# A change to a kernel

A Trainium2 kernel in raw Bass. Each change is traced through the code before it is run; then its result is given, and at the end why.

## The inputs

From the reference program:

~~~python
D_MODEL = 1024
BATCH = 1
SEQ = 1024
DEPTH = 2
N_META = 16
CHUNK = 64
NORM_EPS = 1e-6
GLA_HEADS = 4
GLA_DK = D_MODEL // (2 * GLA_HEADS)
GLA_DV = D_MODEL // GLA_HEADS
GLA_GATE_RANK = 16
GLA_GATE_NORMALIZER = 16.0
GLA_QK = GLA_HEADS * GLA_DK
GLA_V = GLA_HEADS * GLA_DV
GLA_IN = 2 * GLA_QK + 2 * GLA_V + GLA_GATE_RANK
GDN_HEADS = 8
GDN_DK = D_MODEL // GDN_HEADS
GDN_DV = 2 * GDN_DK
GDN_QK = GDN_HEADS * GDN_DK
GDN_V = GDN_HEADS * GDN_DV
GDN_IN = 2 * GDN_QK + 2 * GDN_V + 2 * GDN_HEADS
CONV_WIDTH = 4
N_GLA = (DEPTH + 1) // 2
N_GDN = DEPTH // 2
kernel_name = 'hybrid_gla_gdn_meta'
_drawn_inputs = setup_inputs
def setup_inputs(seed: int = 0) -> dict:
    key = jax.random.key(seed)
    ks = jax.random.split(key, 20)
    f32 = jnp.float32
    def nrm(k, shape, scale):
        return jax.random.normal(k, shape, f32) * scale
    x = nrm(ks[0], (BATCH, SEQ, D_MODEL), 1.0)
    meta_tokens = nrm(ks[1], (N_META, D_MODEL), 1.0)
    gla_norm = 1.0 + nrm(ks[2], (N_GLA, D_MODEL), 0.02)
    gla_w_in = nrm(ks[3], (N_GLA, D_MODEL, GLA_IN), D_MODEL ** -0.5)
    gla_w_gk = nrm(ks[4], (N_GLA, GLA_GATE_RANK, GLA_QK), GLA_GATE_RANK ** -0.5)
    gla_b_gk = nrm(ks[5], (N_GLA, GLA_QK), 0.02)
    gla_head_norm = 1.0 + nrm(ks[6], (N_GLA, GLA_DV), 0.02)
    gla_w_out = nrm(ks[7], (N_GLA, GLA_V, D_MODEL), GLA_V ** -0.5)
    gdn_norm = 1.0 + nrm(ks[8], (N_GDN, D_MODEL), 0.02)
    gdn_w_in = nrm(ks[9], (N_GDN, D_MODEL, GDN_IN), D_MODEL ** -0.5)
    gdn_conv_w = nrm(ks[10], (N_GDN, CONV_WIDTH, 2 * GDN_QK + GDN_V), CONV_WIDTH ** -0.5)
    a_init = jax.random.uniform(ks[11], (N_GDN, GDN_HEADS), f32, 1.0, 16.0)
    gdn_a_log = jnp.log(a_init)
    dt = jnp.exp(jax.random.uniform(ks[12], (N_GDN, GDN_HEADS), f32, math.log(1e-3), math.log(1e-1)))
    gdn_dt_bias = dt + jnp.log(-jnp.expm1(-dt))
    gdn_head_norm = 1.0 + nrm(ks[13], (N_GDN, GDN_DV), 0.02)
    gdn_w_out = nrm(ks[14], (N_GDN, GDN_V, D_MODEL), GDN_V ** -0.5)
    final_norm = 1.0 + nrm(ks[15], (D_MODEL,), 0.02)
    return {'x': x, 'meta_tokens': meta_tokens,
            'gla_norm': gla_norm, 'gla_w_in': gla_w_in, 'gla_w_gk': gla_w_gk, 'gla_b_gk': gla_b_gk,
            'gla_head_norm': gla_head_norm, 'gla_w_out': gla_w_out,
            'gdn_norm': gdn_norm, 'gdn_w_in': gdn_w_in, 'gdn_conv_w': gdn_conv_w, 'gdn_a_log': gdn_a_log,
            'gdn_dt_bias': gdn_dt_bias, 'gdn_head_norm': gdn_head_norm, 'gdn_w_out': gdn_w_out,
            'final_norm': final_norm}
def setup_inputs(seed=0):
    import zlib
    import numpy as np
    out = dict(_drawn_inputs(seed))
    spreads = {}
    factors = {'gla_b_gk': 8.0,
     'gla_head_norm': 4.598,
     'gdn_norm': 4.056,
     'gdn_head_norm': 5.749,
     'final_norm': 2.866}
    for name, (base, spread) in spreads.items():
        noise = np.random.default_rng([zlib.crc32(name.encode()), seed]).standard_normal(out[name].shape)
        drawn = base * np.exp(spread * noise) if base else spread * noise
        out[name] = jnp.asarray(drawn.astype(out[name].dtype))
    for name, factor in factors.items():
        out[name] = (out[name] * factor).astype(out[name].dtype)
    return out
~~~

## The kernel

This version passes the check below. Parts that the changes do not touch are left out, as marked.

~~~python
from contextlib import ExitStack
import math
import numpy as np
import concourse.bass as bass
from concourse import mybir
from concourse.alu_op_type import AluOpType as ALU
F32 = mybir.dt.float32
F32R = mybir.dt.float32r
I32 = mybir.dt.int32
ACT = mybir.ActivationFunctionType
AX = mybir.AxisListType
P = 128
# ... lines 13 to 23 left out
GH, GDK, GDV = 4, 128, 256
GRANK = 16
GQK, GV = GH * GDK, GH * GDV
NH, NDK, NDV = 8, 128, 256
NQK, NV = NH * NDK, NH * NDV
HP = NH // 2
# ... lines 30 to 52 left out
def wait(eng, sem, value):
    if isinstance(value, int) and value <= 0:
        return
    eng.wait_ge(sem, value)
# ... lines 57 to 67 left out
def gla_in(S, T, A, banks, x, meta, norm_w, w_in, w_gk, b_gk, head_norm):
# ... lines 69 to 80 left out
    if True:
# ... lines 82 to 98 left out
        before, behind = (room_b.take([P, GH, NC2]) for n in range(2))
# ... lines 100 to 690 left out
        def tensor(pe, B):
# ... lines 692 to 717 left out
            def meta_tokens(g):
                pe.wait_ge(S("ai_sx"), 2)
                wait(pe, S("ai_meta_sum"), g - 1)
                for kt in range(KT):
                    pe.matmul(meta_bank(g)[0:48, :], gw[:, kt, :], piece_of(hi, kt), start=(kt == 0), stop=False, skip_group_check=True)
                    mm = pe.matmul(meta_bank(g)[0:NMETA, :], gw[:, kt, 0:NMETA], piece_of(lo, kt), start=False, stop=(kt == KT - 1),
                                   skip_group_check=True)
# ... lines 725 to 773 left out
            def gate_low():
                pe.wait_ge(S("ai_gwlo"), 1)
                pe.wait_ge(S("ai_lo"), 2 * NT)
                for kt in range(KT):
                    for m_, w_, h_ in ((48, gw, T.hn_hi), (GRANK, gw, T.hn_lo)):
                        for b, (s, m) in enumerate(SPANS):
                            mm = pe.matmul(bank[4 + b][0:m_, 0:m], w_[:, kt, 0:m_], h_[:, kt, PAD + s:PAD + s + m],
                                           start=(kt == 0 and m_ == 48), stop=(kt == KT - 1 and m_ == GRANK), skip_group_check=True)
# ... lines 782 to 895 left out
def gla_scan(S, T, A, H, bank, F, w_out, x, meta, next_norm):
    B = Tensors()
    if True:
# ... lines 899 to 911 left out
        St = mid.take([P, GH, GDV])
# ... lines 913 to 1011 left out
        def tensor(pe, only_first=False):
# ... lines 1013 to 1034 left out
            def scan(s, has2):
# ... lines 1036 to 1043 left out
                for h in range(GH):
                    mm = pe.matmul(pO[:, h, :], qk[s.j][:, h, 2, :], St[:, h, :], start=(h % 2 == 0), stop=False,
                              skip_group_check=True)
# ... lines 1047 to 1051 left out
                for h in range(GH):
                    mm = pe.matmul(pO[:, h, :], at[:, h, :], v[s.j][:, h, :], start=False, stop=True,
                                   skip_group_check=True)
# ... lines 1055 to 1057 left out
            def first_scan():
# ... lines 1059 to 1065 left out
                for h in range(GH):
                    mm = pe.matmul(pO[:, h, :], at[:, h, :], v[0][:, h, :], start=(h % 2 == 0), stop=True,
                                   skip_group_check=True)
# ... lines 1069 to 1140 left out
        def vector(dve, part="rest"):
# ... lines 1142 to 1146 left out
            def update(s):
# ... lines 1148 to 1151 left out
                for h in range(GH):
                    dve.scalar_tensor_tensor(St[:, h, :], St[:, h, :], decs[:, h, 0:1],
# ... lines 1154 to 1212 left out
            def first():
# ... lines 1214 to 1216 left out
                for h in range(GH):
                    dve.tensor_copy(St[:, h, :], pU[:, h, :]).then_inc(S("as_su"), 1)
# ... lines 1219 to 1377 left out
def invert(dve, sem, flat, stride, size, ct, tt, tmp, fine=False):
    step = 0
    s = 2
    while 2 * s <= size:
        A, X, Cb, _ = blocks(flat, stride, size, s)
        pairs = size // (2 * s)
        np_ = flat.shape[0]
        if s <= 8:
            form = [np_, pairs, s, s]
            n = pairs * s * s
# ... lines 1388 to 1419 left out
        else:
            for m in range(pairs):
# ... lines 1422 to 1427 left out
            for m in range(pairs):
# ... lines 1429 to 1442 left out
            for m in range(pairs):
# ... lines 1444 to 1538 left out
def gdn_in(S, E, T, A, H, bank, w_in):
# ... lines 1540 to 1547 left out
    if True:
# ... lines 1549 to 1639 left out
        def sync(sp, ahead):
# ... lines 1641 to 1726 left out
            def store_decays():
# ... lines 1728 to 1736 left out
                for p in range(2):
                    for hp in range(HP):
                        h = 2 * hp + value_half(hp, p)
                        sp.dma_start(T.kd2m[p * C:p * C + NMETA, hp:hp + 1],
# ... lines 1741 to 2316 left out
def value_half(hp, p):
    return p if hp < HP // 2 else 1 - p
# ... lines 2319 to 2322 left out
def gdn_scan(S, T, A, bank, F, w_out, head_norm, out_norm, out):
    KO = NV // P
    R = [slice(0, C), slice(C, P)]
# ... lines 2326 to 2328 left out
    if True:
        ahead, behind = A.row(0), A.row(0)
        kq = [ahead.take([P, NH, 2, C]) for n in range(2)]
        ek = ahead.take([P, NH, 2, C])
        v = ahead.take([P, HP, NDV])
        um = ahead.take([P, HP, NMETA])
        hnw = ahead.take([P, KO])
        ss = ahead.take([P, HP])
# ... lines 2337 to 2342 left out
        og = [behind.take([P, HP, NDV]) for n in range(2)]
# ... lines 2344 to 2348 left out
        St = behind.take([P, NH, NDV])
        last_hi = A.at(St_at, [P, KO, P], F32R)
        last_lo = [A.at(n, [P, KO // 2, P], F32R) for n in (kq_at, ek_at)]
        vn = behind.take([P, HP, NDV])
        ua = [behind.take([P, HP, 2, C]) for n in range(2)]
        kt = [behind.take([P, HP, NDK]) for n in range(2)]
# ... lines 2355 to 2390 left out
        pK, pQ = (bank[:, 2 * p:2 * p + 2, :].rearrange("p a (b v) -> p (a b) v", v=NDV) for p in range(2))
# ... lines 2392 to 2400 left out
        def sync_ahead(sp):
            for m in range(2):
                sp.dma_start(kq[m][:, :, :, :], T.gdn_kq[m]).then_inc(S(f"ns_in_kq{m}"), 16)
            sp.dma_start(ek[:, :, :, :].rearrange("q h w x -> q (h w x)"),
                         bc(T.gdn_ek[0:1].rearrange("c h x -> c (h x)"), [P, NH * 2 * C])).then_inc(S("ns_in_ek"), 16)
            tokens(sp, v, T.gdn_v, NMETA, C, R, S("ns_in_v"))
            sp.dma_start(hnw[:, :], head_norm).then_inc(S("ns_in_hnw"), 16)
        def sync(sp):
            def load_kq(m):
                wait(sp, S("ns_x"), 2 * (m - 1))
                sp.dma_start(kq[m % 2][:, :, :, :], T.gdn_kq[m]).then_inc(S(f"ns_in_kq{m % 2}"), 16)
# ... lines 2412 to 2415 left out
            def load_ua(m):
# ... lines 2417 to 2419 left out
                for p in range(2):
# ... lines 2421 to 2424 left out
                    sp.dma_start(ua[m % 2][R[p], 0:2, :, :].rearrange("j h w x -> j h (w x)"), src[p, :, 0:2])\
                      .then_inc(S(f"ns_in_ua{m % 2}"), 16)
                    sp.dma_start(ua[m % 2][R[p], 2:4, 0, :], src[p, :, 2:4, 0:C]).then_inc(S(f"ns_in_ua{m % 2}"), 16)
                    sp.dma_start(ua[m % 2][R[p], 2:4, 1, :], src[1 - p, :, 2:4, C:2 * C])\
# ... lines 2429 to 2433 left out
            def load_kt(m):
                wait(sp, S("ns_ds"), 2 * (m - 1))
                keys(kt[m % 2], NMETA + m * C, C, R, S(f"ns_in_kt{m % 2}"))
            def load_v(m):
                wait(sp, S("ns_v"), m)
                tokens(sp, v, T.gdn_v, NMETA + m * C, C, R, S("ns_in_v"))
# ... lines 2440 to 2504 left out
            for n in range(2):
                sp.wait_ge(S(("ni_zhi", "ni_zlo")[n]), KT * F.tiles // TT + 4)
            load_rows(0, 1)
            sp.wait_ge(S("ni_ua_out"), F.ua_all)
            F.z_stored(sp, F.tiles)
            for m in range(2):
                tokens(sp, og[m], T.gdn_z, m * C, C, R[::-1], S(f"ns_in_z{m}"))
            load_ua(1)
            load_v(1)
            sp.wait_ge(S("ni_zdone"), F.tiles + 2)
            load_rows(2, 3)
            for m in range(NCH):
                chunk(m)
            next_h(TT - 3)
            store_out(TT - 2)
            t = TT - 1
            for half in range(2):
                c = slice(half * 512, half * 512 + 512)
                sp.wait_ge(S("ns_final"), t + half + 1)
                sp.dma_start(out[t * P:(t + 1) * P, c], h[t % 2][:, c]).then_inc(S(f"ns_out{t % 2}"), 16)
            for j in range(2):
                sp.wait_ge(S(f"ns_out{j}"), 16 * (TT // 2 + j))
        def tensor(pe):
            def pairs():
                for hp in range(HP):
                    for p in range(2):
                        yield hp, p, value_half(hp, p)
            def quarters():
                for hp in (0, 2, 1, 3):
                    for p in range(2):
                        yield hp, p, value_half(hp, p)
            def out_project(t):
                n = 3 * KO
                if t < TT - 1:
                    wait(pe, S("ns_yd"), 2 * t)
                if t == 0:
                    pe.wait_ge(S("ni_zev"), F.tiles + TT)
                for halves in ((0,), (1,)) if t == TT - 1 else ((0, 1),):
                    for kk in range(KO):
                        whi, wlo = w_row(kk)
                        if halves[0] == 0 and kk % 8 == 0:
                            pe.wait_ge(S("ns_otlo"), 4 * t + 3 + kk // 8)
                        if t == 0:
                            pe.wait_ge(S("ns_whi"), kk + 1)
                            lo_made(pe, kk)
                        o_hi, o_lo = (part[:, kk % 8, :] for part in transposed(t, kk // 8))
                        for e, (o, w_) in enumerate(((o_hi, whi), (o_hi, wlo), (o_lo, whi))):
                            i = 3 * kk + e
                            for half in halves:
                                mm = pe.matmul(pY(t, half).rearrange("p (a b) -> p a b", b=P), o,
                                               w_[:, 4 * half:4 * half + 4, :], start=(i == 0), stop=(i == n - 1))
                                if i == n - 1:
                                    mm.then_inc(S("ns_y"), 1)
                                yield
            def outputs(m):
                pe.wait_ge(S("ns_og"), HP * (m + 1))
                wait(pe, S("ns_otlo"), 2 * m)
                for b in range(2):
                    for a in range(2):
                        for d in range(2):
                            i0 = (a * 2 + d) * 2
                            mm = pe.transpose(pT[b][:, i0:i0 + 2, :], og[m % 2][:, 2 * b + a, d * P:(d + 1) * P], T.eye)
                    mm.then_inc(S("ns_oT"), 1)
            def meta(fill):
                fill(6)
                pe.wait_ge(S("ni_zev"), F.tiles + 2)
                pe.wait_ge(S("ns_in_m"), 96)
                for hp, p, q in pairs():
                    mm = pe.matmul(pK[RM[q], hp, :], um[RM[p], hp, :], vm[RM[p], hp, :], start=(hp % 2 == 0),
                                   stop=True, skip_group_check=True)
                mm.then_inc(S("ns_mv"), 1)
                fill(10)
                pe.wait_ge(S("ns_mkd"), 2)
                pe.wait_ge(S("ns_mvn"), 2)
                for rnd in range(2):
                    for a in range(2):
                        for p in range(2):
                            hp = 2 * rnd + a
                            mm = pe.matmul(pS[rnd][p][:, a, :], ktm[RM[p], hp, :], vn[RM[p], hp, :], start=True, stop=True)
                    mm.then_inc(S("ns_mds"), 1)
# ... lines 2585 to 2592 stand in the diff
                                   stop=True, skip_group_check=True)
                mm.then_inc(S("ns_o"), 1)
            def chunk(m, fill):
                j = m % 2
# ... lines 2597 to 2612 stand in the diff
                fill(after_x)
                pe.wait_ge(S(f"ns_in_ua{m % 2}"), 96 * (m // 2 + 1))
                pe.wait_ge(S("ns_r"), m + 1)
                for hp, p, q in quarters():
                    mm = pe.matmul(pK[R[q], hp, :], ua[m % 2][R[p], hp, 0, :], v[R[p], hp, :],
                                   start=(hp % 2 == 0), stop=True, skip_group_check=True)
# ... lines 2619 to 2624 stand in the diff
                if m == NCH - 1:
                    read_out(m)
                    fill(20)
                    return
                pe.wait_ge(S("ns_kdec"), m + 1)
                if j == 0 and m >= 2:
                    pe.wait_ge(S("ns_otlo"), 2 * m)
                for rnd in range(2):
                    for a in range(2):
                        for p in range(2):
                            hp = 2 * rnd + a
                            mm = pe.matmul(pS[rnd][p][:, a, :], kt[m % 2][R[p], hp, :], vn[R[p], hp, :], start=True, stop=True)
                    mm.then_inc(S("ns_ds"), 1)
                read_out(m)
                fill(rest)
                if j:
                    pe.wait_ge(S("ns_su"), 8 * m + 16)
                    outputs(m - 1)
            stream = F.z_last_group(pe, range(2, TT))
            def fill(k):
                for _ in range(k):
                    next(stream, None)
            meta(fill)
            for m in range(NCH):
                if m >= 2 and m % 2 == 0:
                    fill(2 * 3 * KO)
                    stream = out_project(m // 2 - 1)
                chunk(m, fill)
            outputs(NCH - 1)
            fill(2 * 3 * KO)
            for _ in out_project(TT - 1):
                pass
        def scalar(act):
            def load_z(m):
                wait(act, S("ns_oT"), 2 * (m - 1))
                if m % 2 == 0:
                    F.z_stored(act, F.tiles + m // 2)
                tokens(act, og[m % 2], T.gdn_z, m * C, C, R[::-1], S(f"ns_in_z{m % 2}"))
            def high(m):
                half = m % 2
                for b in range(2):
                    act.wait_ge(S("ns_oT"), 2 * m + b + 1)
                    act.activation(transposed(m // 2, b)[0][:, :, half * C:half * C + C], pT[b], ACT.Copy)\
                       .then_inc(S("ns_othi"), 1)
                if m + 2 < NCH:
                    load_z(m + 2)
            def norm_last():
                t = TT - 1
                wait(act, S("ns_final"), t)
                for half in range(2):
                    act.wait_ge(S("ns_yd"), 2 * t + half + 1)
                    act.activation(junk[:, 4 * half:4 * half + 4, :],
                                   h[t % 2].rearrange("p (a b) -> p a b", b=P)[:, 4 * half:4 * half + 4, :], ACT.Square,
                                   accum_out=(ssl, ss2)[half][:, :]).then_inc(S("ns_ss2"), 1)
            def norm2(t):
                act.wait_ge(S("ns_yd"), 2 * t + 2)
                wait(act, S("ns_final"), t)
                wait(act, S("ns_ss"), HP * min(2 * t + 4, NCH))
                act.activation(junk, h[t % 2].rearrange("p (a b) -> p a b", b=P), ACT.Square,
                               accum_out=ss2[:, :]).then_inc(S("ns_ss2"), 1)
            def split(kk):
                act.wait_ge(S(f"ns_w_in{kk}"), 16)
                k = w_index(kk)
                raw = w_raw(kk)
                act.activation(w_row(kk)[0], raw, ACT.Copy, scale=hnw[:, k:k + 1]).then_inc(S("ns_whi"), 1)
                if on_pool(kk):
                    act.wait_ge(S("ns_whi"), kk + 1)
                    act.activation(raw, raw, ACT.Copy, scale=hnw[:, k:k + 1]).then_inc(S("ns_wsc"), 1)
            SPLITS = {(0, 1): (0, 1), (0, 2): (2,), (1, 0): (3,), (1, 1): (4,), (1, 2): (5, 6), (2, 1): (7, 8),
                      (2, 2): (9, 10, 11, 12), (3, 1): (13, 14, 15)}
            Z_OUT = {(0, 1): (2, 3), (1, 0): (4, 5), (2, 0): (6, 7)}
            def others(m, place):
                for t in Z_OUT.get((m, place), ()):
                    F.z_out(act, F.tiles + t)
                    F.store_z(act, F.tiles + t)
                for kk in SPLITS.get((m, place), ()):
                    split(kk)
            def chunk(m):
                t, j = m // 2, m % 2
                others(m, 0)
# ... lines 2705 to 2718 left out
                wait(act, S("ns_ss"), HP * m)
                wait(act, S("ns_ss2"), t - 1)
                wait(act, S("ns_og"), HP * m)
                scrap = h[0][:, :].rearrange("p (a b) -> p a b", b=P) if m < 2 else junk
                for hp in range(HP):
                    act.activation(scrap[:, 2 * hp:2 * hp + 2, :], pQ[:, hp, :].rearrange("p (a b) -> p a b", b=P),
                                   ACT.Square, accum_out=ss[:, hp:hp + 1]).then_inc(S("ns_ss"), 1)
# ... lines 2726 to 2737 left out
        def vector(dve):
# ... lines 2739 to 2769 left out
            def chunk(m):
                t, j = m // 2, m % 2
                dve.wait_ge(S("ns_in_v"), 32 * m + 32)
                dve.wait_ge(S("ns_x"), 2 * m + 1)
# ... lines 2774 to 2787 left out
                for rnd in range(2 if m < NCH - 1 else 0):
                    dve.wait_ge(S("ns_ds"), 2 * m + rnd + 1)
                    for a in range(2):
                        for p in range(2):
                            hd = 2 * (2 * rnd + a) + value_half(2 * rnd + a, p)
                            dve.scalar_tensor_tensor(St[:, hd, :], St[:, hd, :], T.decb[:, hd, m:m + 1], pS[rnd][p][:, a, :],
# ... lines 2794 to 2797 left out
                for hp in range(HP):
                    dve.scalar_tensor_tensor(og_[:, hp, :], pQ[:, hp, :], ss[:, hp:hp + 1], og_[:, hp, :],
                                             ALU.mult, ALU.mult).then_inc(S("ns_og"), 1)
# ... lines 2801 to 2810 left out
            for rnd in range(2):
                dve.wait_ge(S("ns_mds"), rnd + 1)
                for a in range(2):
                    for p in range(2):
                        hd = 2 * (2 * rnd + a) + value_half(2 * rnd + a, p)
                        dve.tensor_copy(St[:, hd, :], pS[rnd][p][:, a, :]).then_inc(S("ns_su"), 1)
# ... lines 2817 to 2824 left out
        def gpsimd(pool):
            def decayed(m):
                pool.wait_ge(S(f"ns_in_kq{m % 2}"), 16 * (m // 2 + 1))
                pool.wait_ge(S("ns_in_ek"), 16 * m + 16)
                pool.tensor_tensor(kq[m % 2][:, :, :, :], kq[m % 2][:, :, :, :], ek[:, :, :, :], ALU.mult)\
                    .then_inc(S("ns_kqd"), 1)
            def weighed(m):
                pool.wait_ge(S(f"ns_in_kt{m % 2}"), 32 * (m // 2 + 1))
                pool.tensor_tensor(kt[m % 2][:, :, :], kt[m % 2][:, :, :], bc(T.kd2[:, :, m:m + 1], [P, HP, NDK]),
# ... lines 2834 to 2842 left out
            def chunk(m):
# ... lines 2844 to 2847 left out
                pool.wait_ge(S("ns_ss"), HP * (m + 1))
# ... lines 2849 to 2862 left out
            for p in range(2):
                kd_ = T.kd2m[RM[p], :].rearrange("p (h o) -> p h o", o=1)
                pool.tensor_tensor(ktm[RM[p], :, :], ktm[RM[p], :, :], bc(kd_, [NMETA, HP, NDK]), ALU.mult)\
# ... lines 2866 to 2908 left out
def build(nc, a, out):
    T = Tensors()
    with ExitStack() as ctx:
        S = Sems(nc)
# ... lines 2913 to 2954 left out
        T.kd2 = sb("gdn_kd2", [P, HP, NCH])
        T.kd2m = sb("gdn_kd2m", [P, HP])
        T.decb = sb("gdn_decb", [P, NH, NCH])
        with ExitStack() as hctx:
# ... lines 2959 to 2967 left out
            with ExitStack() as gctx:
                T.dec = sb("gla_dec", [P, GH, 2 * NT], F32, gctx)
                bank = hctx.enter_context(nc.psum_tensor("banks", [P, 8, 512], F32))
# ... lines 2971 to 2997 left out
~~~

## The check

Each version is built for the chip and then run in the instruction-level simulator with its race detector on. The run must end, and the outputs must be finite and agree with the reference within bounds. A version can fail by a data race, a semaphore race, a deadlock, NaN or inf, wrong values, a read of memory that it has not written, or a refusal by the build. The simulator fills memory that was never written with NaN and refuses most reads of bytes that still belong to an earlier tile.

## Change 1, to the kernel above

~~~diff
--- before.py
+++ after.py
@@ -2585,8 +2585,8 @@
                 fill(10)
             def plan(m):
                 if m < 2:
-                    return ((14, 8, 40), (8, 10, 38))[m]
-                return ((0, 8, 40), (8, 8, 32))[m % 2]
+                    return ((22, 0, 40), (18, 0, 38))[m]
+                return ((8, 0, 40), (12, 0, 36))[m % 2]
             def read_out(m):
                 for hp, p, q in quarters():
                     mm = pe.matmul(pQ[R[1 - p], hp, :], ua[m % 2][R[q], hp, 1, :], vn[R[q], hp, :], start=False,
@@ -2597,16 +2597,10 @@
                 after_x, after_v, rest = plan(m)
                 pe.wait_ge(S("ns_kqd"), m + 1)
                 pe.wait_ge(S("ns_su"), 8 * m + 8)
-                wait(pe, S("ns_og"), HP * m)
                 for hp, p, q in pairs():
                     hd = 2 * hp + p
                     mm = pe.matmul(pK[R[p], hp, :], kq[m % 2][:, hd, p, :], St[:, hd, :], start=(hp % 2 == 0), stop=True,
                                    skip_group_check=True)
-                mm.then_inc(S("ns_x"), 1)
-                for hp, p, q in pairs():
-                    hd = 2 * hp + p
-                    mm = pe.matmul(pQ[R[1 - p], hp, :], kq[m % 2][:, hd, 1 - p, :], St[:, hd, :], start=(hp % 2 == 0),
-                                   stop=False, skip_group_check=True)
                 mm.then_inc(S("ns_x"), 1)
                 if j == 0 and m >= 2:
                     outputs(m - 1)
@@ -2619,6 +2613,12 @@
                 mm.then_inc(S("ns_v"), 1)
                 if m == NCH - 1:
                     outputs(m - 1)
+                wait(pe, S("ns_og"), HP * m)
+                for hp, p, q in pairs():
+                    hd = 2 * hp + p
+                    mm = pe.matmul(pQ[R[1 - p], hp, :], kq[m % 2][:, hd, 1 - p, :], St[:, hd, :], start=(hp % 2 == 0),
+                                   stop=False, skip_group_check=True)
+                mm.then_inc(S("ns_x"), 1)
                 fill(after_v)
                 pe.wait_ge(S("ns_vn0"), m + 1)
                 pe.wait_ge(S("ns_vn1"), m + 1)
~~~

### Trace

1. Hunks, in order.
   - `plan(m)`: new fill counts for the two streams interleaved on the tensor queue, `F.z_last_group` and `out_project`.
   - Start of `chunk`: `wait(pe, S("ns_og"), HP * m)` and the pQ matmuls (PSUM banks 2-3), with their `ns_x` increment, leave this place. The pK matmuls (banks 0-1) and their `ns_x` increment stay.
   - After `ns_v`: that wait, the pQ matmuls and the increment return, before `fill(after_v)`.
   - No shape, allocation or name is new.

2. Do the fill totals still match the streams? For m=0,1 the old sum is 62+56=118 and the new is 62+56=118. For an even/odd pair the old sum is 48+48=96 and the new is 56+48=104 if 8+0+40 is taken as 56.

3. Correction: 8+0+40 is 48, and 12+0+36 is 48, so the pair sums to 96. `out_project` yields 3·16·2=96 for t<TT-1. The stream length still matches, and `fill(2 * 3 * KO)` flushes any remainder before the stream is replaced.

4. Does the pK write lose protection without the early `ns_og` wait? At m=0 that wait was skipped. At m=1 it was HP·1=4, for the readers of pQ. Readers of chunk 0's pK are covered because PE passed `ns_vn0`/`ns_vn1` ≥ 1. `ns_su` ≥ 16 also stands before the pK write. At m=15 the corresponding values are 15 for each vn semaphore and 128 for `ns_su`. The protection remains.

5. Is pQ still free when its matmuls overwrite it? The vector reads of pQ increment `ns_og` four times per chunk, and `wait(pe, S("ns_og"), HP * m)` still precedes the write. The scalar squares of pQ precede them through `ns_ss`: the pool waits `HP * (m + 1)` in producing what those vector operations use. The printed scalar and vector loops cover all four hp. In addition, `ns_r` m+1 follows the previous chunk's `ns_og` in vector program order, so the moved wait needs nothing later from PE.

6. Do accumulation bits survive? `pairs()` visits hp 0..3. In bank 2, each 64-partition half starts at hp=0; hp=1 lands on cleared bits and overwrites. Bank 3 repeats with hp=2,3. Per the Trainium skill's PSUM page, a start clears bits over its bank and written quadrants only. Between these matmuls and `read_out`, pS matmuls use `start=True`; the old order had those between them too. The pK matmuls with start now precede the pQ group and are in other banks. `read_out` still follows the pQ group and adds.

7. Can the St update overtake the moved St reads? The vector waits `ns_ds` ≥ 2m+rnd+1. PE issues the pS matmuls after pQ, and the TensorE page states that matmuls start and complete in program order. At m=15 no update runs. Thus St is read intact.

8. `ns_x` values: the first increment gives 2m+1, the second 2m+2, both from PE. The vector's r waits 2m+1, now met by pK as before. `load_kq(m)` waits 2(m-1), both increments of chunk m-2: at m=2, value 2. So kq is not overwritten before the pQ read. No printed waiter needs 2m+2 before producing `ns_r`, so the wait on `ns_r` forms no printed cycle.

9. Does an earlier fill block? At m=2, `out_project(0)` now starts in `fill(8)` after `outputs(1)`. It needs `ni_zev` ≥ `F.tiles + TT`, `ns_otlo` ≥ 3, `ns_whi` ≥ 1 and the kk=0 weight split. Formerly the first step came after `ns_v`. If the low-part producer waited for `ns_v` of the same chunk first, PE would hang here. At m=4 the step also asks `ns_yd` ≥ 2. Scalar `high(1)` waits only `ns_oT`, already issued; its call place and the `ns_otlo` and `ns_yd` producers' places are left out, so no cycle can be read.

10. Middle and last trips: an odd chunk's `fill(12)` continues at yield 48, kk=8, needing `ns_otlo` ≥ 4t+4, which the even chunk's `wait_ge(S("ns_otlo"), 2 * m)` already passed. At m=15, `outputs(14)` precedes the moved pQ block and waits `ns_og` ≥ 60, the same value. `read_out(15)` follows pQ.

11. Weighing: data hazards and semaphore values close on printed lines. The riskiest new access is the late pQ overwrite, closed by the moved `ns_og` wait. The earlier `ns_otlo` wait leaves a possible hang, but no printed line shows it. The forecast is a pass, with a deadlock as the main alternative.

Verdict before the run: it passes the check (chance of passing: 62 in 100).

### Result

The version failed with a data race.

~~~text
RaceCondition: Single-core race (core 0)
WRITE(gdn139_4702) without proper synchronization with prior op READ(gdn138_4701) which is PE instruction #7030, but this WRITE is only synchronized with PE instructions through #7025.
Prior Instruction I-10576 :  PE Matmult wait:S[ns_og]>=60 out=[dt.float32@banks_set+263168:[[4096, 64], [1, 256]]] in=[dt.float32@gdn138_4701_set:[[2048, 128], [1, 256]], dt.float32@gdn126_4689_set+64:[[1024, 128], [1, 64]]] start_tensor_calc=True stop_tensor_calc=False tile_size=(128, 64) tile_position=(0, 64) 
Current Instruction I-11907 : ACT Activation wait:S[ns_oT]>=29 out=[dt.float32r@gdn139_4702_set:[[2048, 128], [128, 8], [1, 64]]] in=[dt.float32@banks_set+2048:[[4096, 128], [1, 512]], 0, 1, 0] func=ActivationFunctionType.Copy  update:S[ns_othi]++1
~~~

## Trying a fix

The prior READ is the first moved pQ matmul of chunk 15: it waits `S[ns_og]>=60`, which is HP * 15, and reads `St` (gdn138). The current WRITE is an ACT copy in `high(14)`, since `2 * m + b + 1` is 29 for m=14, b=0. Its output is `last_hi`, placed at `St_at` over `St`. Count 29 comes from the first bank of `outputs(14)`. The change left `if m == NCH - 1: outputs(m - 1)` in place and put the pQ block below it, so #7030 lies past the synchronized #7025. Step 7 looked only at vector updates. The pQ reads must again precede the transposes that release this copy. Moving the call below the second `ns_x` does so and keeps the late pQ. At even m the earlier `outputs(m - 1)` has m - 1 at most 13, outside the last tile.

~~~diff
--- before.py
+++ after.py
@@ -2612,6 +2612,4 @@
                                    start=(hp % 2 == 0), stop=True, skip_group_check=True)
                 mm.then_inc(S("ns_v"), 1)
-                if m == NCH - 1:
-                    outputs(m - 1)
                 wait(pe, S("ns_og"), HP * m)
                 for hp, p, q in pairs():
@@ -2620,4 +2618,6 @@
                                    stop=False, skip_group_check=True)
                 mm.then_inc(S("ns_x"), 1)
+                if m == NCH - 1:
+                    outputs(m - 1)
                 fill(after_v)
                 pe.wait_ge(S("ns_vn0"), m + 1)
~~~

Every chunk 15 read of `St` now precedes the transposes that raise `ns_oT` to 29 and 30, so those counts cover them before `last_hi` is written. The pQ block and `outputs(14)` wait for the same `ns_og` count of 60, so swapping them adds no circular wait, and all totals stay. The remaining risk is another tile over `kq` or `St` released through a left-out line. The run reached chunk 15 before stopping, which makes an earlier fault unlikely. Chance of passing: 88 in 100.

The patched version passed the check.

In this run the detector found no race in the patched order, and the new fill counts finish; the patched version was not run on a chip. The patch cures the fault: the `ns_oT` increments of `outputs(14)` again follow the pQ reads. It keeps the late pQ block in every chunk and gives up only the place of `outputs(14)` ahead of that block in the last chunk. The printed lines show no second place to mend. The lines that set `St_at` and define `transposed` are left out; that the copy writes bytes of `St` rests on the name `St_at` and on the reported race between gdn138 and gdn139.

## Why change 1 failed

A semaphore orders only the work that stands before its increment. That rule, with the placement of `last_hi` at `St_at`, decides the case. Before the change, the pQ matmuls stood ahead of `outputs(14)`. The Trainium skill's TensorE page has matmuls completing in program order, so the transposes' increment then implied that St had been read. A chip would be exposed too, since engines are independent and nothing else printed orders the pair.

The trace in hindsight. Step 7 went wrong: "At m=15 no update runs. Thus St is read intact." The first sentence holds, but the second does not follow from it. The step tested only the vector's update as a writer of St. The last output tile gives the same bytes a second name.

Step 10 met the decisive order, "`outputs(14)` precedes the moved pQ block", but compared only `ns_og` values and did not ask what the `ns_oT` increment sets free. Following that increment to the wait in `high(14)`, and asking whether `transposed(7, 0)[0]` is the `last_hi` placed at `St_at`, would have raised the write that nothing printed orders after the read.

The possible hang of step 9 did not occur: the patched version keeps the same fill counts and completed. Step 11's claim that the data hazards close is false for the same reason as step 7.

To carry over. When reads of a buffer move later past a signalling call on the same engine, list every writer of that buffer's bytes, under any name, and check for each trip, the last included, which write the earlier signal releases and whether another wait still orders it after the reads.
